# A change to a kernel

A Trainium2 kernel in raw Bass. Each change is traced through the code before it is run; then its result is given, and at the end why.

## The inputs

From the reference program:

~~~python
D_MODEL = 1024
BATCH = 1
SEQ = 1024
DEPTH = 1
DEC_BATCH = 8
DEC_SEQ = 1
PAST_LEN = 4096
PAGE_SIZE = 128
A_HEADS = 4
A_DH = 64
B_HEADS = 4
B_DH = 64
CMP_BLOCK = 64
SEL_BLOCK = 64
TOPK_BLOCKS = 16
WINDOW = 512
C_HEADS = 4
C_DK = 32
C_DV = 64
C_RANK = 16
GLA_TAU = 16.0
GLA_CHUNK = 64
M_HEADS = 4
M_DH = 64
N_BRANCH = 4
BRANCH_W = 256
N_GROUPS = 4
E_PER_GROUP = 4
N_EXPERTS = N_GROUPS * E_PER_GROUP
TOP_IN_GROUP = 2
D_EXPERT = 256
N_BUCKETS = 32
MAX_DIST = 128
QBLK = 128
EPS = 1e-6
BIG = 1e9
N_IN = sum(w for _, w in IN_LAYOUT)
kernel_name = 'hybrid_sb_nsa_gla_hmoe_step'
~~~

The reference program's inputs, by name, type and shape:

~~~text
x_prompt: float32 [1, 1024, 1024]
x_sample: float32 [8, 1, 1024]
mem_prompt: float32 [1, 256, 1024]
cache_sb_k: float32 [1, 320, 128, 4, 64]
cache_sb_v: float32 [1, 320, 128, 4, 64]
cache_nsa_cmp_k: float32 [1, 320, 128, 64]
cache_nsa_cmp_v: float32 [1, 320, 128, 64]
cache_nsa_sel_k: float32 [1, 320, 128, 64]
cache_nsa_sel_v: float32 [1, 320, 128, 64]
cache_nsa_win_k: float32 [1, 8, 512, 64]
cache_nsa_win_v: float32 [1, 8, 512, 64]
state_gla: float32 [1, 8, 4, 32, 64]
cache_mem_k: float32 [1, 8, 256, 4, 64]
cache_mem_v: float32 [1, 8, 256, 4, 64]
page_table: int32 [8, 32]
norm_mix_g: float32 [1, 1024]
norm_ffn_g: float32 [1, 1024]
norm_mem_g: float32 [1, 1024]
w_in: float32 [1, 1024, 6556]
gla_gate_up: float32 [1, 16, 128]
gla_gate_b: float32 [1, 128]
gla_norm_g: float32 [1, 64]
nsa_pe_k: float32 [1, 64, 64]
nsa_pe_v: float32 [1, 64, 64]
nsa_phi_k: float32 [1, 64, 64]
nsa_phi_v: float32 [1, 64, 64]
nsa_qn_g: float32 [1, 64]
nsa_kn_g: float32 [1, 3, 64]
mem_qn_g: float32 [1, 64]
mem_kn_g: float32 [1, 64]
w_mem_kv: float32 [1, 1024, 512]
w_branch: float32 [1, 4, 256, 1024]
w_out: float32 [1, 1024, 1024]
rel_bias: float32 [32, 4]
w_grp: float32 [1, 1024, 4]
b_grp: float32 [1, 4]
w_rt: float32 [1, 1024, 16]
b_rt: float32 [1, 16]
w_eg: float32 [1, 16, 1024, 256]
w_eu: float32 [1, 16, 1024, 256]
w_ed: float32 [1, 16, 256, 1024]
~~~

## The kernel

This version passes the check below. Parts that the changes do not touch are left out, as marked.

~~~python
import math
from contextlib import ExitStack
import numpy as np
import concourse.bass as bass
from concourse import mybir
F32 = mybir.dt.float32
F32R = mybir.dt.float32r
I32 = mybir.dt.int32
U32 = mybir.dt.uint32
ALU = mybir.AluOpType
ACT = mybir.ActivationFunctionType
AX = mybir.AxisListType
D = 1024
KD = D // 128
SEQ = 1024
NT = SEQ // 128
NB = 8
NCOL = SEQ + NB
# ... lines 19 to 23 left out
CH = 492
# ... lines 25 to 36 left out
def bucket(dist):
    n = np.maximum(dist, 0)
    nf = np.maximum(n, 1).astype(np.float32)
    large = 16 + (np.log(nf / np.float32(16)) / np.float32(math.log(8)) * np.float32(16)).astype(np.int32)
    return np.where(n < 16, n, np.minimum(large, 31))
def onehot(dist):
    row = np.where(dist < 0, 32, bucket(dist))
    return (np.arange(33).reshape((33,) + (1,) * dist.ndim) == row[None]).astype(np.float32)
# ... lines 45 to 47 left out
def shape_constants():
    p = np.arange(128)
# ... lines 50 to 59 left out
    c["bd256"] = 1.0 * ((a // 32) == (np.arange(256)[None, :] // 64))
    c["ind2"] = ((a // 64) == np.arange(2)[None, :]) / 64.0
    c["hcol"] = np.stack([p < 64, p >= 64], 1)
    c["eye88"] = 1.0 * np.broadcast_to((np.arange(64) // 8) == (np.arange(64) % 8), (128, 64))
# ... lines 64 to 69 left out
    c["blk4"] = 1.0 * (a == (np.arange(256)[None, :] // 64))
    c["pair"] = ((a // 2) == np.arange(64)[None, :]) / 64.0
    c["rep16"] = 1.0 * (a == (np.arange(64)[None, :] % 16))
    c["cbd"] = 1.0 * ((a // 16) == (np.arange(256)[None, :] // 64))
    c["restart"] = np.broadcast_to(1.0 * ((np.arange(128) % 32) != 31), (128, 128))
    c["expand"] = 1.0 * (a == (b // 2))
    c["jlti"] = 1.0 * (np.arange(64)[None, :] < a)
    forced = 1e9 * np.isin(np.arange(64), (0, 63)).astype(np.float64)
    c["forced"] = np.broadcast_to(forced, (128, 64))
    c["blk128"] = 1.0 * ((a % 32) == (np.arange(256)[None, :] // 64))
    c["onehot8"] = 1.0 * (a == (np.arange(1024)[None, :] // 128))
    t = np.arange(NT + 1)[None, :]
    valid = (t < NT) | (a < NB)
    c["iota"] = np.arange(128)[None, :] - 128.0
    c["slot_lo"] = 128.0 * np.arange(NSLOT + 1)[None, :]
    c["slot_id"] = 1.0 * np.arange(NSLOT)[None, :]
    c["valid"] = 1.0 * valid
    c["token"] = (t * 128 + a) * valid
    c["upto"] = 1.0 * (np.arange(NE)[None, :] <= np.arange(NE)[:, None]).reshape(1, -1)
    c["row"] = 1.0 * a
    c["strict3"] = 1.0 * (a > b)
    c["restart3"] = np.broadcast_to(1.0 * ((np.arange(256) % 32) != 31), (128, 256))
    at, out, cols = {}, [], 0
    for name, v in c.items():
        v = np.broadcast_to(v, (128, v.shape[1])).astype(np.float32)
        at[name] = (cols, v.shape[1])
        cols += v.shape[1]
        out.append(v)
    return at, np.ascontiguousarray(np.concatenate(out, 1))
def distance_onehots():
    p = np.arange(128)
    parts = [onehot(np.arange(OHC) - 1023)]
    r = np.arange(NSEL)[:, None]
    parts.append(onehot(np.where(r < 32, PAST - 32 * p[None] - r, np.where(p[None] == 0, 0, -1))).reshape(33, -1))
    r = np.arange(NWIN)[:, None]
    parts.append(onehot(np.where(r < 4, 512 - 4 * p[None] - r, np.where(p[None] == 0, 0, -1))).reshape(33, -1))
    parts.append(onehot(PAST - 64 * np.arange(64) - 63))
    parts.append(onehot(255 - np.arange(NEAR)))
    return np.ascontiguousarray(np.concatenate(parts, 1))
def row_offsets():
    p = np.arange(128)[:, None]
    return np.ascontiguousarray(np.concatenate([(p % 4) * 8 + np.arange(8)[None], p % 4], 1).astype(np.int32))
class Chain:
    def __init__(self, eng, sem):
        self.eng, self.sem, self.base, self.n = eng, sem, 0, 0
    def __call__(self, ins):
        self.n += 1
        ins.then_inc(self.sem, 1)
        self.eng.wait_ge(self.sem, self.base + self.n)
    def enter(self, i, per):
        self.start = self.base + self.n
        self.base, self.n, self.per = self.start + i * per, 0, per
    def leave(self, trips, unrolled=1):
        assert self.n == self.per * unrolled, f"chain {self.sem}: {self.n} steps in the body"
        self.base, self.n = self.start + trips * self.per, 0
CHAIN_V1, CHAIN_A1 = 11, 6
SMALL = 10240
def build(nc, I, O, consts_at, C_d, OH_d, RO_d, stages):
    ctx = ExitStack()
    with ctx:
        ctx.enter_context(nc.allow_non_contiguous_dma(reason="small gains and biases"))
        def sb(name, shape, dt=F32):
            return ctx.enter_context(nc.sbuf_tensor(name, shape, dt))
        def sem(name):
            live.append(nc.alloc_semaphore(name))
            return live[-1]
# ... lines 136 to 140 left out
        hT_d = nc.dram_tensor("hT_scratch", [128, KD, SEQ], F32).ap()
        srow_h = nc.dram_tensor("sample_rows", [NB, RW], F32)
        srow_d = srow_h.ap()
# ... lines 144 to 149 stand in the diff
        def K(name, r=128):
            a, w = consts_at[name]
            return cst[0:r, a:a + w] if a < c_early else late[0:r, a - c_early:a - c_early + w]
        eps = sb("eps", [128, 1])
        one = sb("one", [128, 1])
        g_mix, g_ffn, g_mem = sb("g_mix", [128, KD]), sb("g_ffn", [128, KD]), sb("g_mem", [128, KD])
        qn_gain = sb("qn_gain", [128, 640])
        kn_mem = sb("kn_mem", [128, 64])
        kn_cmp = sb("kn_cmp", [128, 64])
        g_gla = sb("g_gla", [128, 64])
        pe_kv = sb("pe_kv", [64, 2, 64])
        phi_kv = sb("phi_kv", [64, 2, 64])
        pe_mean = sb("pe_mean", [64, 2])
        gate_up = sb("gate_up", [16, 128])
        gate_b = sb("gate_b", [1, 128])
        tab = sb("tab", [33, 4])
        TT = sb("TT", [128, 8, SEQ])
        OT = sb("OT", [128, 8, NCOL])
        kmT = sb("kmT", [64, 2, 16])
        hT_s = sb("hT_s", [128, KD, NB])
        idx_all = sb("page_rows", [128, 9 * NB], I32)
        small = sb("small", [128, SMALL])
        ksum = small[:, SMALL - 1024:].rearrange("p (b n d) -> p b n d", b=NB, n=2)
        first_stages = ctx.enter_context(ExitStack())
        def sb1(name, shape):
            return first_stages.enter_context(nc.sbuf_tensor(name, shape, F32))
        VA = sb1("VA", [128, NT, 256])
# ... lines 177 to 180 left out
        arena = sb1("arena", [128, KD * NP1])
        W1 = arena[:, :].rearrange("p (j n) -> p j n", j=KD)
        wmem = TT[:, 0:4, :].rearrange("p a b -> p (a b)").rearrange("p (j n) -> p j n", j=KD)
        early = OT[:, 0:4, :].rearrange("p a b -> p (a b)")
# ... lines 185 to 189 left out
        late = arena[:, 0:late_w]
        cursor, room = [0], [small]
        def tmp(*dims, r=128):
            n = int(np.prod(dims))
            v = room[0][0:r, cursor[0]:cursor[0] + n]
            cursor[0] += n
            assert cursor[0] <= SMALL, cursor[0]
            if len(dims) == 2:
                return v.rearrange("p (a b) -> p a b", a=dims[0])
            if len(dims) == 3:
                return v.rearrange("p (a b c) -> p a b c", a=dims[0], b=dims[1])
            return v
# ... lines 202 to 230 left out
        km8 = TT[0:8, 5, :].rearrange("p (a b) -> p a b", a=8)
        oh8 = TT[0:8, 6, :].rearrange("p (a b) -> p a b", a=8)
        S0s = TT[:, 4, 0:512].rearrange("p (a b) -> p a b", a=8)
        S1s = TT[:, 4, 512:1024].rearrange("p (a b) -> p a b", a=8)
# ... lines 235 to 238 left out
        (c_in, w_in_s, x_in, hT_out, rows_out, kv_out, const_ready, rstd_ready, xn_ready, xn_tp, hts_first, hts_ready,
         kv_done, kv_p, proj_done, p_ready, sq_ready, ss_ready, r_ready, qn_ready, qn_tp, tt_evac, slots_ready,
# ... lines 241 to 243 left out
         ot_evac, pool_done, seT_done, seT_ready, supd_done, supd_used, sbd_ready, chA, chV, w_done, gla_out, head_in, win_out) = (
            sem(n) for n in (
                "c_in", "w_in_s", "x_in", "hT_out", "rows_out", "kv_out", "const_ready", "rstd_ready", "xn_ready",
                "xn_tp", "hts_first", "hts_ready", "kv_done", "kv_p", "proj_done", "p_ready", "sq_ready", "ss_ready", "r_ready",
                "qn_ready", "qn_tp", "tt_evac", "slots_ready", "kv_tp", "mk_ready", "km_done", "km_evac", "aT_tp",
                "aT_ready", "pre_done", "ln_ready", "sp_ready", "cum_done", "clip_ready", "exps_ready", "gl_ready",
                "att_done", "attm_ready", "upd_done", "sb_ready", "oc_done", "sa_ready", "sq2_ready", "s4_ready",
                "r4_ready", "er_ready", "oc_ready", "msc_done", "nmx_ready", "mp_ready", "mpt_tp", "mpt_evac",
# ... lines 252 to 257 stand in the diff
        W1_d = w_in.rearrange("(p j) n -> p j n", j=KD)
        x_p = I["x_prompt"][0]
        x_s = I["x_sample"][:, 0, :]
# ... lines 261 to 270 left out
        def _(sp_e):
            def load(dst, src, s=c_in):
                sp_e.dma_start(dst, src).then_inc(s, 16)
                if s is c_in:
                    CIN[0] += 16
# ... lines 276 to 279 left out
            load(x_first[1], mem_d[128:256, :], first_in[1])
            load(x_first[2][0:8, :], x_s, first_in[2])
            load(g_mix[:, :], I["norm_mix_g"][0].rearrange("(p j) -> p j", j=KD), head_in)
# ... lines 283 to 288 stand in the diff
            load(g_ffn[:, :], I["norm_ffn_g"][0].rearrange("(p j) -> p j", j=KD))
            for h in range(4):
# ... lines 291 to 296 left out
            for n, (a, b) in enumerate((("nsa_pe_k", "nsa_phi_k"), ("nsa_pe_v", "nsa_phi_v"))):
# ... lines 298 to 325 left out
            def tile(i, last=False):
                rows = bass.ds(i * 128, 128)
                sp_e.wait_ge(hts_ready, i + 4)
                sp_e.dma_start(hT_d[:, :, rows], hTs).then_inc(hT_out, 16)
                if not last:
                    sp_e.wait_ge(xn_ready, i + 4)
                    sp_e.dma_start(xt, x_p[bass.ds(i * 128 + 128, 128), :]).then_inc(x_in, 16)
                sp_e.wait_ge(p_ready, i * NCH + 2 * NCH)
                for c, o in ((SBK, 2), (SBV, 3)):
                    sp_e.dma_start(O[o][0, 0, rows].rearrange("t h d -> t (h d)"),
                                   P[:, c:c + 256]).then_inc(rows_out, 16)
                for c, o in ((KC, 4), (VC, 5), (VS, 7)):
                    sp_e.dma_start(O[o][0, 0, rows, :], P[:, c:c + 64]).then_inc(rows_out, 16)
                sp_e.wait_ge(qn_ready, i + 2)
                sp_e.dma_start(O[6][0, 0, rows, :], QN[:, QNS:QNS + 64]).then_inc(rows_out, 16)
            sp_e.wait_ge(sbd_ready, 8)
            load(O[21][0].rearrange("b h k v -> (h k) b v"), S1s, gla_out)
            with sp_e.Fori(0, NT - 1) as i:
# ... lines 344 to 358 left out
        def _(pool):
            def tile(i):
                for dst, src, w in ((VA, SBV, 256), (VSt, VS, 64), (VWt, VW, 64), (NGt, NG, 12)):
                    if dst is VA:
                        pool.wait_ge(p_ready, i * NCH + 2 * NCH)
                    nc.gpsimd.tensor_copy(dst[:, bass.ds(i, 1), :], P[:, None, src:src + w])
                pool.wait_ge(qn_ready, i + 2)
# ... lines 366 to 372 stand in the diff
            chain = Chain(act, chA)
            A = nc.scalar.activation
            def norm(k, R):
# ... lines 376 to 382 left out
                wait_min(act, xn_ready, k)
# ... lines 384 to 390 left out
            def mem_rows(u):
                act.wait_ge(kv_done, u + 1)
# ... lines 393 to 420 left out
            def tile(i, R, ahead=False, rows=False):
# ... lines 422 to 439 left out
                if i is not None:
                    cols = bass.ds(i * 128, 128)
                    act.wait_ge(qn_tp, m + 1)
                    A(TT[:, 0:8, cols], bank(0, 2).rearrange("p (a b) -> p a b", a=8), ACT.Copy)
# ... lines 444 to 450 left out
                if i is not None:
                    act.wait_ge(km_done, i + 1)
                    A(kmT[:, :, bass.ds(i * 2, 2)], bank(4)[0:64, 0:4].rearrange("p (a b) -> p a b", a=2),
# ... lines 454 to 471 left out
                if i is not None:
# ... lines 473 to 486 left out
                    A(OT[:, 4:8, cols], bank(7).rearrange("p (a b) -> p a b", a=4), ACT.Copy).then_inc(ot_evac, 1)
                else:
                    norm(k + 2, 128)
                    act.wait_ge(ot_tp, 1)
                    A(OT[:, 4:6, SEQ:NCOL], bank(7)[:, 0:256].rearrange("p (a b) -> p a b", a=2)[:, :, 0:8],
# ... lines 492 to 496 left out
            with act.Fori(0, NT - 2) as i:
# ... lines 498 to 503 left out
        def _(dve):
# ... lines 505 to 515 left out
            def normed_rows(k, R):
# ... lines 517 to 519 left out
                V.tensor_scalar(xn[0:R, :], x[0:R, :], rstd[0:R, :], None, ALU.mult).then_inc(xn_ready, 1)
            def norm(k, R, gain, used=None):
                normed_rows(k, R)
                dve.wait_ge(xn_tp, k + 1)
                if used is not None:
                    dve.wait_ge(kv_done, used)
# ... lines 526 to 540 left out
                V.tensor_tensor(rows, rows, kn_mem[:, None, :].broadcast_to([128, 4, 64]), ALU.mult).then_inc(mk_ready, 1)
            norm(0, 128, g_mem)
            norm(1, 128, g_mem, used=1)
# ... lines 544 to 549 stand in the diff
                    dve.wait_ge(hT_out, i * 16)
                dve.wait_ge(xn_tp, i + 4)
                for half in range(2):
# ... lines 553 to 556 left out
            def tile(i, R, ahead=False, rows=False):
# ... lines 558 to 572 left out
                def part(dst, src, r, n):
                    return V.tensor_tensor(QN[0:R, dst:dst + 64 * n].rearrange("p (a b) -> p a b", b=64),
                                           P[0:R, src:src + 64 * n].rearrange("p (a b) -> p a b", b=64),
                                           r10[0:R, r:r + n, None].broadcast_to([R, n, 64]), ALU.mult)
                part(QNB, NQ, 0, 4)
                part(QNM, MQ, 4, 4)
                part(QNS, KS, 8, 1)
                chain(part(QNW, KW, 9, 1))
# ... lines 581 to 669 left out
            with dve.Fori(0, NT - 2) as i:
# ... lines 671 to 676 left out
        def _(pe):
            MM, TR = nc.tensor.matmul, nc.tensor.transpose
            ident = K("ident")
            def transposes(k, R):
                pe.wait_ge(xn_ready, k + 1)
# ... lines 682 to 685 left out
            for u in range(2):
# ... lines 687 to 690 left out
                last.then_inc(kv_done, 1)
# ... lines 692 to 714 left out
            def project_sample(c):
# ... lines 716 to 719 left out
                for j in range(KD):
                    for s in range(2):
                        at = c * CH + s * (CH // 2)
                        last = MM(bank(PBANK[c])[64 * s:64 * s + NB, 0:CH // 2], hTs[:, j, 0:NB], W1[:, j, at:at + CH // 2],
                                  start=(j == 0), stop=(j == KD - 1), skip_group_check=True)
                last.then_inc(proj_done, 1)
            def tile(i, R, ahead=False):
# ... lines 727 to 734 left out
                if i is not None:
                    for n, c in enumerate((KC, VC)):
# ... lines 737 to 743 left out
                if i is not None:
                    pe.wait_ge(ot_evac, m)
                    for a, (src, c) in enumerate(((P, SBQ), (P, SBQ + 128), (P, SBK), (P, SBK + 128), (QN, 0),
# ... lines 747 to 828 left out
            with pe.Fori(0, NT - 1) as i:
# ... lines 830 to 834 left out
        def big(*dims, r=128):
            n = int(np.prod(dims))
            v = arena[0:r, acur[0]:acur[0] + n]
# ... lines 838 to 865 left out
        ring_at = acur[0]
# ... lines 867 to 870 left out
        cursor[0] = 0
        OH1 = small[0:33, 0:OH1W]
# ... lines 873 to 878 left out
        lcm, pcm, pcT = tmp(4, 16), tmp(4, 16), tmp(128, r=64)
        nmc = tmp(4)
# ... lines 881 to 900 stand in the diff
                 "pc_exp", "pc_ready", "pc_tp", "pc_evac", "oc2_done", "oB_ready", "o_read", "oc2_read", "oB_tp", "oB_evac", "ch2A", "ch2V",
                 "ch2P")
        S2 = {n: sem(n) for n in names}
        units = [(t, kb) for t in range(NT) for kb in range(t, -1, -1)]
# ... lines 905 to 911 left out
        @block.sync
        def _(sy):
# ... lines 914 to 923 stand in the diff
              .then_inc(S2["skew_in"], 16)
# ... lines 925 to 945 stand in the diff
            def softmax_queries(t):
                for a in range(2):
                    for hh in range(2):
                        r = slice(64 * hh, 64 * hh + 64)
                        last = G.tensor_copy(QBbd[t % 2][r, a, hh, :], TT[r, 4 + a, t * 128:t * 128 + 128])
                last.then_inc(S2["bdB"], 1)
            off_diagonal(QAbd[0]).then_inc(S2["bd_zero"], 1)
            for t in range(NT):
                cols = slice(t * 128, t * 128 + 128)
                if t >= 2:
                    pool.wait_ge(S2["z_done"], sum(1 for u in units if u[0] <= t - 2))
                for hh in range(2):
                    r = slice(64 * hh, 64 * hh + 64)
                    last = G.tensor_scalar(QAbd[t % 2][r, :, hh, :], TT[r, 0:2, cols], 0.125, None, ALU.mult)
                last.then_inc(S2["bdA"], 1)
                if not t:
                    for b in (QAbd[1], QBbd[0], QBbd[1]):
                        last = off_diagonal(b)
                    last.then_inc(S2["bd_zero"], 1)
# ... lines 965 to 995 stand in the diff
            ident = K("ident")
            lookups = [(4 * j, OH1[:, 1856 - 64 * j:1984 - 64 * j]) for j in range(30)]
            lookups += [(120 + 4 * r, OH1[:, OHC + 128 * r:OHC + 128 * r + 128]) for r in range(NSEL - 1)]
            lookups += [(120 + 4 * (NSEL - 1 + r), OH2[:, 128 * r:128 * r + 128]) for r in range(NWIN + 1)]
            def biases(x):
                if x in (2, 4):
                    pe.wait_ge(S2["oh2_in"], 16)
                    if x == 4:
                        pe.wait_ge(S2["near_ready"], 1)
# ... lines 1005 to 1008 left out
                    last.then_inc(S2["near_ps"], 1)
                if x == 6:
                    pe.wait_ge(S2["near_ready"], 2)
                    for n in range(2):
                        last = MM(bank(7)[0:64, n:n + 1], pe_kv[:, n, :], ind_col, start=True, stop=True)
                    last.then_inc(S2["pm_done"], 1)
                if x == 7:
                    pe.wait_ge(S2["oh_in"], 16)
                    o = 128 + 128 * NWIN
                    MM(bank(6)[0:4, 320:384], tab[:, :], OH2[:, o:o + 64], start=True, stop=True)
                if 7 <= x < 15:
                    for at, rows in lookups[(x - 7) * 9:(x - 7) * 9 + 9]:
                        last = MM(bank(6)[:, at:at + 4], rows, tab[:, :], start=True, stop=True)
                    if x == 14:
                        last.then_inc(S2["bias_ps"], 1)
                if x == 9:
                    pe.wait_ge(S2["km2_ready"], 1)
                    for n in range(2):
                        last = MM(bank(7)[0:16, 64 * n:64 * n + 64], kmT[:, n, :], phi_kv[:, n, :], start=True, stop=True)
                    last.then_inc(S2["kc_done"], 1)
# ... lines 1029 to 1033 left out
            for x in range(len(units) + 3):
                u = x - 1
                if x == 4:
                    pe.wait_ge(S2["c2_in"], 16)
                biases(x)
                if x < len(units):
                    t, kb = units[x]
                    z = zbank(x)
                    pe.wait_ge(S2["bdA"], t + 1)
                    if x >= 3:
                        pe.wait_ge(S2["a_ready"], x - 2)
                    for a in range(2):
                        last = MM(z[:, a * 256:a * 256 + 256], TT[:, 2 + a, kb * 128:kb * 128 + 128],
# ... lines 1047 to 1053 left out
                if 0 <= v < len(units):
                    t, kb = units[v]
                    pe.wait_ge(S2["spA_ready"], v + 1)
                    last = MM(zbank(v), K("negtri"), spu[v % 2], start=False, stop=True, skip_group_check=True)
                    if kb < t:
                        pe.wait_ge(S2["R_ready"], v)
# ... lines 1060 to 1063 left out
                if 0 <= w:
                    t, kb = units[w]
# ... lines 1066 to 1073 left out
                    last.then_inc(S2["av_done"], 1)
            pe.wait_ge(S2["oA_evac"], NT)
            pe.wait_ge(S2["kc_ready"], 1)
            for j in range(len(jobs) + 3):
                if j < len(jobs):
                    t, h, kind = jobs[j]
                    k0, n = span(t, kind)
                    pe.wait_ge(S2["bdB"], t + 1)
                    if j >= 2:
                        pe.wait_ge(S2["s_ready"], j - 1)
                    for c in range(0, n * 128, 512):
                        w = min(512, n * 128 - c)
                        last = MM(bank(2 * (j % 2), 2)[:, c:c + w], QBbd[t % 2][:, h // 2, h % 2, :],
                                  TT[:, 6 + kind, k0 * 128 + c:k0 * 128 + c + w], start=True, stop=True)
# ... lines 1088 to 1134 left out
        def _(act):
# ... lines 1136 to 1139 left out
            for u in range(len(units) + 2):
                if u == 10:
                    act.wait_ge(S2["kc_done"], 1)
# ... lines 1143 to 1145 left out
                if u < len(units):
# ... lines 1147 to 1154 left out
                if 0 <= v < len(units):
                    act.wait_ge(S2["tri_done"], v + 1)
                    if v >= 2:
                        act.wait_ge(S2["av_done"], v - 1)
                    A(au[v % 2], zbank(v), ACT.Exp).then_inc(S2["a_ready"], 1)
                w = u - 2
                if 0 <= w and units[w][1] == 0:
                    t = units[w][0]
                    act.wait_ge(S2["av_done"], w + 1)
                    A(OT[:, 0:2, t * 128:t * 128 + 128], bank(2 + t % 2)[:, 0:256].rearrange("p (a b) -> p a b", a=2),
                      ACT.Copy).then_inc(S2["oA_evac"], 1)
            for j in range(len(jobs) + 3):
# ... lines 1167 to 1185 left out
                if t >= 1 and step == (4 if t < NT else 2):
                    act.wait_ge(S2["oB_tp"], t)
                    A(OT[:, 2:4, (t - 1) * 128:t * 128], bank(7)[:, 0:256].rearrange("p (a b) -> p a b", a=2),
# ... lines 1189 to 1193 left out
                    act.wait_ge(S2["pc_tp"], t + 1)
                    A(pcT, bank(7)[0:64, 64:192], ACT.Copy).then_inc(S2["pc_evac"], 1)
        @block.vector
# ... lines 1197 to 1211 stand in the diff
            def biases(u):
                if u in (2, 4):
                    n = u // 2
                    dve.wait_ge(S2["near_ps"], n)
                    V.tensor_copy(near[:, u - 2:u, :], PS[:, 3072:4096].rearrange("p (h x) -> p h x", h=2)[:, :, 0:NEAR]).then_inc(S2["near_ready"], 1)
                if u == 7:
                    dve.wait_ge(S2["pm_done"], 1)
# ... lines 1219 to 1221 left out
                    last.then_inc(S2["km2_ready"], 1)
# ... lines 1223 to 1232 left out
                if u == 16:
                    dve.wait_ge(S2["bias_ps"], 1)
# ... lines 1235 to 1238 left out
                    V.tensor_copy(bcmp[0:4, :], bank(6)[0:4, 320:384]).then_inc(S2["bias_ready"], 1)
                if u == 18:
                    dve.wait_ge(S2["skew_in"], 16)
# ... lines 1242 to 1245 left out
            for u in range(len(units) + 2):
                if u == 7:
                    dve.wait_ge(S2["c2_in"], 16)
                biases(u)
                if u < len(units):
                    t, kb = units[u]
# ... lines 1252 to 1257 left out
                    if kb == t:
                        V.tensor_copy(Rsum[u % 3], spu[u % 2]).then_inc(S2["R_ready"], 1)
                    else:
                        dve.wait_ge(S2["R_ready"], u)
                        V.tensor_tensor(Rsum[u % 3], Rsum[(u - 1) % 3], spu[u % 2], ALU.add).then_inc(S2["R_ready"], 1)
# ... lines 1263 to 1269 stand in the diff
                    k0, n = span(t, kind)
                    dve.wait_ge(S2["sc_done"], j + 1)
                    if j >= 2:
# ... lines 1273 to 1315 left out
        NR, NKR, NVR, NKT = 32, 3, 5, 5
        tpool = [TT[:, :, :].rearrange("p a b -> p (a b)"), 0]
# ... lines 1318 to 1335 left out
        cursor[0] = 0
# ... lines 1337 to 1352 left out
        assert cursor[0] <= SMALL - 1024, cursor[0]
        score_rows = [v[:, :, :].rearrange("p a b -> p (a b)") for v in (VSt, VWt, KWt)] + [tmp(512), tmp(128)]
        assert cursor[0] <= SMALL - 1024, cursor[0]
        KT = [VA[:, 2 * n:2 * n + 2, :].rearrange("p a b -> p (a b)") for n in range(4)]
# ... lines 1357 to 1362 left out
        S3 = {n: sem("samples_" + n) for n in names}
        ks_in = [sem(f"sel_k_in{n}") for n in range(NKR)]
        vs_in = [sem(f"sel_v_in{n}") for n in range(NB)]
        krow_in = [sem(f"samples_krow_in{n}") for n in range(2)]
        vrow_in = [sem(f"samples_vrow_in{n}") for n in range(NB)]
# ... lines 1368 to 1372 left out
        def _(sy):
# ... lines 1374 to 1376 left out
            sy.dma_start(gall.rearrange("p (b g) -> p b g", b=NB), bass.AP(srow_h, RG, [[0, 128], [RW, NB], [1, 12]]))\
              .then_inc(S3["gall_in"], 16)
            def key_rows(b):
                def load(dst, src):
                    sy.dma_start(dst, src).then_inc(krow_in[b % 2], 16)
# ... lines 1382 to 1390 left out
            def value_rows(b):
                def load(dst, src):
                    sy.dma_start(dst, src).then_inc(vrow_in[b], 16)
# ... lines 1394 to 1411 left out
        def _(pool):
            G = nc.gpsimd
            for x in Ks + Vs[0:NVR]:
                G.memset(x[:, NR, :], 0.0)
            for x in WK + WV[0:NVR]:
                G.memset(x[:, 4, :], 0.0)
            G.memset(OT[:, 0:2, SEQ:NCOL], 0.0)
            G.memset(qpair, 0.0).then_inc(S3["zeroS"], 1)
            pool.wait_ge(S3["zeroS"], 1)
            def gather(dst, n, b, s):
                G.indirect_dma_start(dst[:, 0:NR, :].rearrange("p a b -> p (a b)"), None, sel_caches[n],
                                     bass.IndirectOffsetOnAxis(ap=idx_all.bitcast(U32)[:, 9 * b + 8:9 * b + 9], axis=0)).then_inc(s, 16)
# ... lines 1424 to 1438 left out
        def _(pe):
# ... lines 1440 to 1466 left out
            def columns(b, g):
                at = NKT * (b // 4) + g
                pe.wait_ge(S3["row_evac"], b * NKT + g + 1)
                if at >= 2:
                    pe.wait_ge(S3["sel_used"], at - 1)
# ... lines 1472 to 1555 left out
        def _(act):
# ... lines 1557 to 1559 left out
            def turned(b):
                for g in range(NKT):
                    i = b * NKT + g
                    act.wait_ge(S3["kt_tp"], i + 1)
                    src, dst = bank(1 + i % 2), KT[i % 4]
                    if g == NKT - 1:
                        src, dst = src[0:64, 0:128], dst[0:64, 0:128]
                    A(dst, src, ACT.Copy).then_inc(S3["kt_evac"], 1)
# ... lines 1568 to 1611 left out
        def _(dve):
# ... lines 1613 to 1629 left out
            def sel_keys(quad):
                for g in range(NKT):
                    at = NKT * quad + g
                    dve.wait_ge(S3["row_tp"], at + 1)
# ... lines 1634 to 1742 left out
        TC = NCOL // 3
# ... lines 1744 to 1761 left out
        cursor[0] = 0
# ... lines 1763 to 1771 left out
        hT_in = [sem(f"hT_in{c}") for c in range(4)]
        gate_in = [sem(f"gate_in{n}") for n in range(2)]
        k_in, v_in = ([sem(f"{x}_page_in{n}") for n in range(3)] for x in "kv")
        q_in = [sem(f"q_in{n}") for n in range(2)]
        (gu_done, sg_ready, mrg_done, mtmp_ready, xhigh_ready, xlow_ready, whigh_ready, wlow_ready, c3_in, kA_used, vA_used, z_ready,
         lab_ready, suf_ready, X_done, w_ready, aA_ready, om_ready, oT_done, oaT_ready, w0_in, U0_done, ps_zero, wout0_in, chV3, chA3) = (
            sem("gates_" + n) for n in ("gu_done", "sg_ready", "mrg_done", "mtmp_ready", "xhigh_ready", "xlow_ready", "whigh_ready", "wlow_ready",
# ... lines 1779 to 1794 left out
        def _(sy):
            def load(w):
                j, n = w // 4, w % 4
                if w >= 2:
                    sy.wait_ge(gu_done, 3 * (w - 1))
                sy.dma_start(wgate[w % 2][:, :, :], W1_d[:, :, NP1 + n * D + j * 128:NP1 + n * D + j * 128 + 128]).then_inc(gate_in[w % 2], 16)
                sy.dma_start(wbr[w % 2], br_d[n][:, :, j * 128:j * 128 + 128]).then_inc(gate_in[w % 2], 16)
# ... lines 1802 to 1813 left out
            for n, name in enumerate(("strict3", "restart3", "blk128")):
                a, w = consts_at[name]
                dst = (strict3, restart3, blk128)[n]
                sy.dma_start(dst, C_d[:, a:a + w]).then_inc(c3_in, 16)
# ... lines 1818 to 1829 left out
        def _(pool):
            G = nc.gpsimd
            def keys(g):
                if g >= 3:
                    pool.wait_ge(kA_used, g - 2)
                G.indirect_dma_start(kring[g % 3], None, sbk, bass.IndirectOffsetOnAxis(
                    ap=idx_all.bitcast(U32)[:, 9 * (g // 8) + g % 8:9 * (g // 8) + g % 8 + 1], axis=0)).then_inc(k_in[g % 3], 16)
            def values(g):
                if g >= 3:
                    pool.wait_ge(vA_used, g - 2)
                G.indirect_dma_start(vring[g % 3], None, sbv, bass.IndirectOffsetOnAxis(
                    ap=idx_all.bitcast(U32)[:, 9 * (g // 8) + g % 8:9 * (g // 8) + g % 8 + 1], axis=0)).then_inc(v_in[g % 3], 16)
# ... lines 1842 to 1846 left out
        def _(pe):
# ... lines 1848 to 1871 left out
            for u in range(NU):
# ... lines 1873 to 1882 left out
                G, U = bank(u % 3)[:, 0:TC], bank(3 + u % 2)[:, 0:TC]
# ... lines 1884 to 1954 left out
        def _(dve):
# ... lines 1956 to 2001 left out
            for u in range(NU):
                w, c = u // 3, u % 3
                j, n = w // 4, w % 4
                U = bank(3 + u % 2)[:, 0:TC]
                dst = mT[:, j:j + 1, c * TC:c * TC + TC]
# ... lines 2007 to 2009 left out
                if n == 0:
                    V.tensor_tensor(dst, sgm[u % 2][:, None, :], U[:, None, :], ALU.mult).then_inc(mrg_done, 1)
                else:
# ... lines 2013 to 2016 left out
                    V.tensor_tensor(dst, dst, mtmp[:, None, :], ALU.add).then_inc(mrg_done, 1)
# ... lines 2018 to 2034 left out
        arena = sb("arena_last", [128, KD * NP1])
# ... lines 2036 to 2046 left out
        cursor[0], room[0] = 0, arena[:, KD * NP1 - SMALL:KD * NP1]
# ... lines 2048 to 2063 left out
        before = tmp(128)
# ... lines 2065 to 2068 left out
        nsl, csum, base = tmp(NE), tmp(NE), tmp(NE)
# ... lines 2070 to 2079 left out
        S4 = {n: sem(n) for n in NM4}
        xm_out = [sem(f"xm_out{n}") for n in range(2)]
        wout_in = [sem(f"w_out_in{n}") for n in range(KD - 3)]
# ... lines 2083 to 2278 left out
            chain(V.tensor_scalar(eslot, eslot, 128.0, RC("row"), ALU.mult, ALU.add))
# ... lines 2280 to 2303 left out
        cursor[0], room[0] = 0, small
# ... lines 2305 to 2317 left out
        S5 = {n: sem(n) for n in NM5}
        rows_in = [sem(f"rows_in{n}") for n in range(NBUF)]
        gu_in = [sem(f"gu_in{n}") for n in range(NBUF)]
        dn_in = [sem(f"dn_in{n}") for n in range(NBUF)]
        o_out = [sem(f"o_out{n}") for n in range(2)]
        back_in = [sem(f"back_in{n}") for n in range(NGB)]
# ... lines 2324 to 2328 left out
        def _(sy):
            dst = slots_d.rearrange("(s p) d -> p s d", p=128)
            with sy.Fori(0, NQ5) as q:
                for n, at in enumerate((q * 4, q * 4 + 1, q * 4 + 2, q * 4 + 3)):
                    sy.wait_ge(S5["o_ready5"], q * 4 + (n + 1))
                    sy.dma_start(dst[:, bass.ds(at, 1), :], orows[n % 2][:, None, :]).then_inc(o_out[n % 2], 16)
            for t in range(NTS):
                sy.wait_ge(S5["row_done"], 2 * (t + 1))
                dst = O[0][0, t * 128:t * 128 + 128, :] if t < NT else O[1][:, 0, :]
                sy.dma_start(dst, x2[0:R_(t), t, :]).then_inc(S5["y_out"], 16)
            sy.wait_ge(S5["y_out"], 16 * NTS)
        @block.gpsimd
        def _(pool):
            G = nc.gpsimd
# ... lines 2343 to 2348 left out
            def gather(dst, src, idx, s, limit=None):
                skip = {} if limit is None else dict(bounds_check=limit, oob_is_err=False)
                G.indirect_dma_start(dst, None, src, bass.IndirectOffsetOnAxis(ap=idx.bitcast(U32), axis=0), **skip).then_inc(s, 16)
            def slot(q, n, first=False):
# ... lines 2353 to 2355 left out
                G.tensor_copy(idx5[n][:, None, :], slotI[:, bass.ds(q * 4 + n, 1), :]).then_inc(S5["idx_set"], 1)
# ... lines 2357 to 2378 left out
        def _(pe):
            MM, TR = nc.tensor.matmul, nc.tensor.transpose
            ident = K("ident")
            def wait(s, v):
                at = v if isinstance(v, int) else pe.snap(v)
                pe.wait_ge(S5["zero5"], 1)
                pe.wait_ge(s, at)
# ... lines 2386 to 2516 left out
def kernel(**inputs):
# ... lines 2518 to 2520 left out
    at, table = shape_constants()
# ... lines 2522 to 2529 left out
~~~

## The check

Each version is built for the chip and then run in the instruction-level simulator with its race detector on. The run must end, and the outputs must be finite and agree with the reference within bounds. A version can fail by a data race, a semaphore race, a deadlock, NaN or inf, wrong values, a read of memory that it has not written, or a refusal by the build. The simulator fills memory that was never written with NaN and refuses most reads of bytes that still belong to an earlier tile.

## Change 1, to the kernel above

~~~diff
--- before.py
+++ after.py
@@ -144,6 +144,7 @@
         skew_d = nc.dram_tensor("near_bias", [128, 4, NEAR], F32)
         osam_d = nc.dram_tensor("sample_branch_rows", [NB, 1024], F32).ap()
         xm_d = nc.dram_tensor("normed_rows", [NCOL, D], F32).ap()
+        sums_d = nc.dram_tensor("block_sums", [128, 2, 512], F32).ap()
         slots_d = nc.dram_tensor("slot_rows", [NSLOT * 128, D], F32).ap()
         c_early, c_late = consts_at["negones"][0], consts_at["onehot8"][0]
         cst = sb("cst", [128, c_early])
@@ -252,6 +253,13 @@
                 "mo_done", "om_ready", "ot_tp", "ot_evac", "pool_done", "seT_done", "seT_ready", "supd_done",
                 "supd_used", "sbd_ready", "chA", "chV", "w_done", "gla_out", "head_in", "win_out"))
         first_in = [sem(f"first_in{n}") for n in range(3)]
+        pt_in, idx_ready, cmp_half, sums_out = (sem(n) for n in ("pt_in", "idx_ready", "cmp_half", "sums_out"))
+        cmp_in = [sem(f"cmp_in{n}") for n in range(2)]
+        cmp_caches = [I[n][0].rearrange("n (s r) d -> (n s) (r d)", r=32) for n in ("cache_nsa_cmp_k", "cache_nsa_cmp_v")]
+        cmp_set = [TT[:, 0:4, 512:1024], OT[:, 4:8, 512:1024]]
+        idxf = OT[:, 7, 256:256 + NB]
+        idx_pt = OT[:, 7, 264:264 + NB].bitcast(I32)
+        idx_c = OT[:, 7, 272:272 + 9].bitcast(I32)
         w_chunk_in = [sem(f"w_chunk_in{n}") for n in range(5)]
         x_first = [xt, OT[:, 4, 0:SEQ], OT[:, 5, 0:SEQ]]
         w_in = I["w_in"][0]
@@ -283,6 +291,9 @@
             load(kn_mem[:, :], I["mem_kn_g"][0:1].broadcast_to([128, 64]), head_in)
             for c in range(NCH):
                 load(W1[:, :, c * CH:c * CH + CH], W1_d[:, :, c * CH:c * CH + CH], w_chunk_in[c])
+            load(idx_c, RO_d, pt_in)
+            for s in range(4):
+                load(idx_pt[s:128:4, :], I["page_table"].rearrange("b j -> j b"), pt_in)
             sp_e.wait_ge(xn_ready, 1)
             load(xt, x_p[0:128, :], x_in)
             load(TT[0:8, 6, :], C_d[0:8, c_late:c_late + 1024])
@@ -366,7 +377,40 @@
                 nc.gpsimd.tensor_copy(KWt[:, bass.ds(i, 1), :], QN[:, None, QNW:QNW + 64]).then_inc(pool_done, 1)
             nc.gpsimd.memset(NGt[:, :, :], 0.0).then_inc(pool_done, 1)
             pool.wait_ge(pool_done, 1)
-            with pool.Fori(0, NT) as i:
+            G = nc.gpsimd
+            def cmp_gather(g):
+                if g >= 2:
+                    pool.wait_ge(cmp_half, 5 * (g - 1))
+                for q in range(4):
+                    G.indirect_dma_start(cmp_set[g % 2][:, q, :], None, cmp_caches[g % 2][:, 512 * q:512 * q + 512],
+                                         bass.IndirectOffsetOnAxis(ap=idx_all.bitcast(U32)[:, 9 * (g // 2) + 8:9 * (g // 2) + 9], axis=0))\
+                     .then_inc(cmp_in[g % 2], 16)
+            def cmp_sum(g):
+                x = cmp_set[g % 2]
+                pool.wait_ge(cmp_in[g % 2], 64 * (g // 2 + 1))
+                at = 512 + 64 * (g % 8)
+                for n, (dst, a, b) in enumerate(((x[:, 0:2, :], x[:, 0:2, :], x[:, 2:4, :]), (x[:, 0, :], x[:, 0, :], x[:, 1, :]),
+                                                 (x[:, 0, 0:256], x[:, 0, 0:256], x[:, 0, 256:512]),
+                                                 (x[:, 0, 0:128], x[:, 0, 0:128], x[:, 0, 128:256]),
+                                                 (TT[:, 7 - g // 8, at:at + 64], x[:, 0, 0:64], x[:, 0, 64:128]))):
+                    G.tensor_tensor(dst, a, b, ALU.add).then_inc(cmp_half, 1)
+                    pool.wait_ge(cmp_half, 5 * g + n + 1)
+            pool.wait_ge(idx_ready, 1)
+            pool.wait_ge(kv_done, 2)
+            pool.wait_ge(xn_ready, 3)
+            cmp_gather(0)
+            cmp_gather(1)
+            for part in range(4):
+                if part:
+                    tile(part - 1)
+                for g in range(4 * part, 4 * part + 4):
+                    cmp_sum(g)
+                    if g + 2 < 2 * NB:
+                        cmp_gather(g + 2)
+            for a in range(2):
+                pool.dma_start(sums_d[:, a, :], TT[:, 7 - a, 512:1024]).then_inc(sums_out, 16)
+            pool.wait_ge(sums_out, 32)
+            with pool.Fori(3, NT) as i:
                 tile(i)
         @block.scalar
         def _(act):
@@ -544,6 +588,15 @@
             mem_keys(0)
             norm(2, NB, g_mix, used=2)
             mem_keys(1)
+            dve.wait_ge(pt_in, 80)
+            chain(V.tensor_scalar(idxf, idx_pt, 32.0, None, ALU.mult))
+            for b in range(NB):
+                last = V.tensor_scalar(idx_all[:, 9 * b:9 * b + 8], idx_c[:, 0:8], idxf[:, b:b + 1], None, ALU.add)
+            chain(last)
+            chain(V.tensor_scalar(idxf, idx_pt, 4.0, None, ALU.mult))
+            for b in range(NB):
+                last = V.tensor_scalar(idx_all[:, 9 * b + 8:9 * b + 9], idx_c[:, 8:9], idxf[:, b:b + 1], None, ALU.add)
+            last.then_inc(idx_ready, 1)
             def normed(i, R):
                 dve.wait_ge(proj_done, (i + 1) * NCH)
                 if not (isinstance(i, int) and i == 0):
@@ -881,20 +934,8 @@
         gB = tmp(NT, 12)
         oBs, oB2, oB3 = tmp(256), tmp(256), tmp(256)
         cursor[0] += 128
-        idxf = tmp(NB)
-        idx_pt = small[:, cursor[0]:cursor[0] + NB].bitcast(I32)
-        idx_c = small[:, cursor[0] + NB:cursor[0] + NB + 9].bitcast(I32)
-        cursor[0] += NB + 9
         assert cursor[0] <= SMALL - 1024
-        cring = [small[:, 2048 * n:2048 * n + 2048] for n in range(3)]
-        cmp_caches = [I[n][0].rearrange("n (s r) d -> (n s) (r d)", r=32) for n in ("cache_nsa_cmp_k", "cache_nsa_cmp_v")]
-        NCA = 6
-        late_ring = [arena[:, ring_at + 2048 * n:ring_at + 2048 * n + 2048] for n in range(2)]
-        cmp_buf = lambda g: cring[g % 3] if g < NCA else late_ring[g % 2]
-        cmp_in = [sem(f"cmp_in{n}") for n in range(5)]
-        cmp_sem = lambda g: cmp_in[g % 3] if g < NCA else cmp_in[3 + g % 2]
-        cmp_turn = lambda g: g // 3 + 1 if g < NCA else (g - NCA) // 2 + 1
-        names = ("pt_in", "idx_ready", "cmp_half", "c2_in", "oh_in", "oh2_in", "near_ps", "near_ready", "skew_out", "skew_in", "bias_ps", "bias_used", "bias_ready", "pm_done", "pm_ready", "km2_ready", "kc_done",
+        names = ("pt_in", "c2_in", "oh_in", "oh2_in", "near_ps", "near_ready", "skew_out", "skew_in", "bias_ps", "bias_used", "bias_ready", "pm_done", "pm_ready", "km2_ready", "kc_done",
                  "kc_sq", "kc_r", "kc_n", "kc_tp", "kc_ready", "bd_zero", "bdA", "bdB", "z_done", "l_ready", "spA_ready",
                  "tri_done", "a_ready", "R_ready", "av_done", "oA_evac", "sc_done",
                  "s_ready", "p_ready2", "pt_tp", "pt_evac", "o_done", "gB_e", "gB_ready", "lc_done", "lc_ready",
@@ -914,10 +955,7 @@
             sy.dma_start(late, C_d[:, c_early:c_late]).then_inc(S2["c2_in"], 16)
             sy.dma_start(OH2, OH_d[:, OH1W:]).then_inc(S2["oh2_in"], 16)
             sy.dma_start(OH1, OH_d[:, 0:OH1W]).then_inc(S2["oh_in"], 16)
-            sy.dma_start(idx_c, RO_d).then_inc(S2["pt_in"], 16)
-            for s in range(4):
-                sy.dma_start(idx_pt[s:128:4, :], I["page_table"].rearrange("b j -> j b")).then_inc(S2["pt_in"], 16)
-            sy.wait_ge(S2["near_ready"], 2)
+            sy.dma_start(small[:, SMALL - 1024:], sums_d.rearrange("p a x -> p (a x)")).then_inc(S2["pt_in"], 16)
             sy.dma_start(skew_d.ap(), near).then_inc(S2["skew_out"], 16)
             sy.wait_ge(S2["skew_out"], 16)
             sy.dma_start(BS[:, :, 768:1024], bass.AP(skew_d, 127, [[4 * NEAR - 1, 128], [NEAR, 4], [1, 256]]))\
@@ -925,21 +963,6 @@
         @block.gpsimd
         def _(pool):
             G = nc.gpsimd
-            def cmp_gather(g):
-                if 3 <= g < NCA or g >= NCA + 2:
-                    pool.wait_ge(S2["cmp_half"], 5 * (g - (2 if g < NCA else 1)))
-                G.indirect_dma_start(cmp_buf(g), None, cmp_caches[g % 2],
-                                     bass.IndirectOffsetOnAxis(ap=idx_all.bitcast(U32)[:, 9 * (g // 2) + 8:9 * (g // 2) + 9], axis=0))\
-                 .then_inc(cmp_sem(g), 16)
-            def cmp_sum(g):
-                x = cmp_buf(g)
-                pool.wait_ge(cmp_sem(g), 16 * cmp_turn(g))
-                for n, w in enumerate((1024, 512, 256, 128, 64)):
-                    dst = x[:, 0:w] if w > 64 else ksum[:, g // 2, g % 2, :]
-                    G.tensor_tensor(dst, x[:, 0:w], x[:, w:2 * w], ALU.add).then_inc(S2["cmp_half"], 1)
-                    pool.wait_ge(S2["cmp_half"], 5 * g + n + 1)
-            CMP_AT = (0, 0, 0, 0, 0, 0, 4, 2)
-            CMP_LATE = (0, 2, 1, 1, 1, 1, 2, 2)
             def off_diagonal(b):
                 G.memset(b[64:128, :, 0, :], 0.0)
                 return G.memset(b[0:64, :, 1, :], 0.0)
@@ -965,31 +988,12 @@
                 if t == 2:
                     softmax_queries(0)
                     softmax_queries(1)
-                first = sum(CMP_AT[0:t])
-                if CMP_AT[t]:
-                    pool.wait_ge(S2["bdA"], t + 1)
-                    pool.wait_ge(S2["idx_ready"], 1)
-                    pool.wait_ge(S2["bias_ps"], 1)
-                for g0 in range(first, first + CMP_AT[t], 2):
-                    for g in (g0, g0 + 1):
-                        cmp_gather(g)
-                    for g in (g0, g0 + 1):
-                        pool.wait_ge(cmp_sem(g), 16 * cmp_turn(g))
-                    for g in (g0, g0 + 1):
-                        cmp_sum(g)
             for t in range(NT):
                 if t >= 2:
                     pool.wait_ge(S2["sc_done"], 8 * (t - 1))
                     pool.wait_ge(S2["lc_done"], t - 1)
                     softmax_queries(t)
-                if t:
-                    pool.wait_ge(S2["bdB"], t + 1)
-                    if t == 1:
-                        pool.wait_ge(S2["av_done"], len(units))
-                        pool.wait_ge(S2["R_ready"], len(units))
-                    for g in range(NCA + sum(CMP_LATE[0:t]), NCA + sum(CMP_LATE[0:t + 1])):
-                        cmp_gather(g)
-                        cmp_sum(g)
+            pool.wait_ge(S2["pt_in"], 16)
         @block.tensor
         def _(pe):
             MM, TR = nc.tensor.matmul, nc.tensor.transpose
@@ -1197,15 +1201,6 @@
         def _(dve):
             V = nc.vector
             chain = Chain(dve, S2["ch2V"])
-            dve.wait_ge(S2["pt_in"], 80)
-            chain(V.tensor_scalar(idxf, idx_pt, 32.0, None, ALU.mult))
-            for b in range(NB):
-                last = V.tensor_scalar(idx_all[:, 9 * b:9 * b + 8], idx_c[:, 0:8], idxf[:, b:b + 1], None, ALU.add)
-            chain(last)
-            chain(V.tensor_scalar(idxf, idx_pt, 4.0, None, ALU.mult))
-            for b in range(NB):
-                last = V.tensor_scalar(idx_all[:, 9 * b + 8:9 * b + 9], idx_c[:, 8:9], idxf[:, b:b + 1], None, ALU.add)
-            last.then_inc(S2["idx_ready"], 1)
             dve.wait_ge(S2["gB_e"], 1)
             chain(V.tensor_scalar(gB[:, :, :], gB[:, :, :], 1.0, None, ALU.add))
             chain(V.reciprocal(gB[:, :, :], gB[:, :, :]))
@@ -1263,7 +1258,6 @@
             dve.wait_ge(S2["bias_ready"], 1)
             def heads(ap):
                 return ap.rearrange("p (a b) -> p a b", b=64)
-            dve.wait_ge(S2["cmp_half"], 5 * NCA)
             for j in range(len(jobs) + 3):
                 if j < len(jobs):
                     t, h, kind = jobs[j]
~~~

### Trace

1. The diff, in order:
   - DRAM: new `sums_d`, [128, 2, 512].
   - Stage 1 names: `pt_in`, `idx_ready`, `cmp_half`, `sums_out`, `cmp_in[0..1]`; `cmp_set` in TT[:, 0:4, 512:1024] and OT[:, 4:8, 512:1024]; `idxf`, `idx_pt`, `idx_c` in OT[:, 7, 256:281].
   - Stage 1 SP: five index loads on `pt_in`.
   - Stage 1 Pool: gathers and folding sums between tiles 0 to 2, results to TT[:, 7] and TT[:, 6], columns 512:1024, then to `sums_d`; the loop starts at 3.
   - Stage 1 DVE: builds `idx_all`.
   - Stage 2 names: index temporaries, rings and three semaphore names go.
   - Stage 2 SP: index loads go, `sy.wait_ge(S2["near_ready"], 2)` goes, a load of the sums into `small[:, SMALL - 1024:]` comes.
   - Stage 2 Pool: gather and sum code goes; a wait on `pt_in` 16 comes.
   - Stage 2 DVE: index arithmetic and the `cmp_half` wait go.

2. Index loads. `load(idx_c, RO_d, pt_in)` plus four strided loads give 5 × 16 = 80, and DVE has `dve.wait_ge(pt_in, 80)`, the full total. `idx_c` has 9 columns, 272:281, and RO_d has 8 + 1 columns. These bytes lie in OT row 7, outside `x_first` (rows 4 and 5). `s is c_in` is false for them, so CIN does not change. Could OT's ordinary writer hit them early? ACT writes `OT[:, 4:8, cols]`, reaching columns 256:384 at tile 2, while DVE's index work comes in its program before its tile work. The printed lines show no conflict.

3. `idx_all` values. DVE multiplies by 32 and chains, writes 8 columns for 8 batches, chains, multiplies by 4, chains, then writes column 9b+8. The last write increments `idx_ready`; Pool waits for 1. The arithmetic is the removed stage 2 block, unchanged. These chain steps stand before the Fori bodies, and `enter` takes `self.base + self.n`, so the counts carry over.

4. Gather counts. Each `cmp_gather(g)` issues four DMAs, 64 on `cmp_in[g % 2]`, and `cmp_sum(g)` waits for `64 * (g // 2 + 1)`.
   - g = 0 waits for 64 and g = 2 for 128; g = 14 waits for 512 after eight turns.
   - Gather g = 2 first waits `cmp_half` 5, which cmp_sum(0) reaches; g = 15 waits 70, which cmp_sum(13) reaches.
   - So two turns on one semaphore never overlap, although the four DMAs of one turn do share it; only the full 64 is waited for.
   - `cmp_half` is waited at 5g + n + 1 after each add.

5. Folding. q0,q1 + q2,q3 gives 1024 columns; q0 + q1 gives 512; then 256, 128 and 64. The last goes to TT[:, 7 - g // 8, 512 + 64(g % 8)]. g = 0 gives TT[:, 7, 512:576] and g = 15 gives TT[:, 6, 960:1024]. In `sums_d`, slot g is 64g, that is b·128 + n·64, the layout of `ksum` with (b n d). The order agrees.

6. Is `cmp_set` free when gathered into? TT[:, 0:4] is `wmem`, read until `kv_done` 2, which Pool awaits. OT rows 4 and 5 hold `x_first[1]` and `x_first[2]`, read last by the row scaling that increments `xn_ready` to 3; Pool awaits 3. Tiles 0 to 3 write TT, and OT rows 4 to 7, in columns 0:512 only.
   Can tile 4 write columns 512:640 early? It needs a new QN. Pool's tile(3) reads QN only after `sums_out` 32. The DVE wait on `pool_done` that should close this lies in left-out lines, so that edge is not printed.
   `TT[0:8, 6, :]` is also loaded as `oh8`. Its readers are left out; Pool first writes row 6 at g = 8, after its tile(1), which waits for `p_ready` 3 NCH. This is not settled by printed lines.

7. Is the sliced source `cmp_caches[...][:, 512 * q:512 * q + 512]` legal for an indirect gather? Columns 512q of a 2048-wide row are in bounds. The Trainium skill does not say how the builder treats a column offset in that source, so a refusal is possible but not shown.

8. Pool and SP in stage 1: any cycle? SP issues the index loads before its `xn_ready` 1 wait. DVE's index work follows `mem_keys(1)` and needs only those loads. Pool's tiles 0 to 2 come between sums that need nothing from later tiles. No cycle appears. The `sums_d` stores follow completed adds, and `sums_out` 32 is awaited before the stage ends.

9. Stage 2 sums load. `small[:, SMALL - 1024:]` is `ksum`. The stage 2 temporaries are asserted to end at SMALL - 1024. The load increments `S2["pt_in"]` to 16 and Pool waits for 16. The removed names `idx_ready` and `cmp_half` have no remaining use in the printed stage 2 lines. The removed ring buffers leave with their `bias_ps` and `av_done` waits, which protected only those rings.

10. Stage 2 SP, the skew path. What orders the read of `near` now? The queue reads: load `late`, load OH2, load OH1, load sums, then
   `sy.dma_start(skew_d.ap(), near).then_inc(S2["skew_out"], 16)`.
   The writer of `near` is DVE: `V.tensor_copy(near[:, u - 2:u, :], ...).then_inc(S2["near_ready"], 1)`, at u = 2 and u = 4. In the old code `near_ready` 2 stood between them. In the new code nothing printed does.

11. Could an earlier, left-out wait on the same queue cover it? DVE waits for `near_ps`, which PE raises at x = 2 after `pe.wait_ge(S2["oh2_in"], 16)`. That load of OH2 is issued on this very SP queue, just ahead. A wait for `near_ready` 2 before the OH2 load could never be met, and none stands between that load and the skew store. So no left-out line of this queue can order the store.

12. Do the other semaphores help? `skew_out` is raised by the store and only gates the read back. `skew_in` gates DVE at u = 18, long after its writes of `near`, so it does not hold the writes back either. The DMA page's warning fits: engines consume their queues without waiting on semaphores, and any wait must be on the issuing sequencer. The DMA read of `near` and DVE's two writes therefore have no edge in either direction.

13. What the store meets in time: PE cannot start its x = 2 lookups before OH2 lands, and DVE copies only after that; SP issues the store straight behind its loads. So the store reads `near` before or during the writes. The bias would also be wrong or unwritten, but the unordered pair comes first, on every schedule.

14. Weighing. The gather counts, folding and index building close; two stage 1 edges rest on left-out lines, and the sliced gather source carries some risk of a refusal. The missing `near_ready` wait is certain: the store to `skew_d` reads SBUF that DVE writes with no order. The forecast is a data race on `near`; stale or unwritten bias values would follow behind it.

Verdict before the run: it fails with a data race (chance of passing: 4 in 100).

### Result

The version was refused by the build.

~~~text
AssertionError: indirect_dma_start: the indexed AP [[2048, 1280], [1, 512]] (in_ when in_offset is given, out when out_offset is given) must be contiguous. The chip reads each indexed row at base + index * (product of the sizes after the offset axis) and ignores the AP's strides. Index a contiguous view instead, for example flatten the tensor and multiply the indices by the real row stride.
  line 2521, in kernel: build(nc, aps, outs, at, aps["shape_table"], aps["distance_table"], aps["row_table"], None)
  line 369, in build: @block.gpsimd
  line 401, in _: cmp_gather(0)
  line 385, in cmp_gather: G.indirect_dma_start(cmp_set[g % 2][:, q, :], None, cmp_caches[g % 2][:, 512 * q:512 * q + 512],
~~~

## Trying a fix

The message refuses the source view [[2048, 1280], [1, 512]]: rows of 512 elements at a stride of 2048. `cmp_caches[g % 2][:, 512 * q:512 * q + 512]` in `cmp_gather` makes it, and the chip would step 512 per index. A repair needs contiguous rows and matching indices. Columns 9b to 9b+7 of `idx_all` hold 32·page + 8·(p % 4) + k, exactly the row of eighth k in a view of 256-element rows. Eight gathers therefore need no new index storage and raise 8 × 16 = 128 per turn. Behind it lies the missing `near_ready` wait of steps 10 to 13, restored before the skew store. The name string `"pt_in"` is also allocated in both stages; the first is made distinct in case names must be unique.

~~~diff
--- before.py
+++ after.py
@@ -254,7 +254,7 @@
                 "supd_used", "sbd_ready", "chA", "chV", "w_done", "gla_out", "head_in", "win_out"))
         first_in = [sem(f"first_in{n}") for n in range(3)]
-        pt_in, idx_ready, cmp_half, sums_out = (sem(n) for n in ("pt_in", "idx_ready", "cmp_half", "sums_out"))
+        pt_in, idx_ready, cmp_half, sums_out = (sem(n) for n in ("stage1_pt_in", "idx_ready", "cmp_half", "sums_out"))
         cmp_in = [sem(f"cmp_in{n}") for n in range(2)]
-        cmp_caches = [I[n][0].rearrange("n (s r) d -> (n s) (r d)", r=32) for n in ("cache_nsa_cmp_k", "cache_nsa_cmp_v")]
+        cmp_caches = [I[n][0].rearrange("n (s r) d -> (n s) (r d)", r=4) for n in ("cache_nsa_cmp_k", "cache_nsa_cmp_v")]
         cmp_set = [TT[:, 0:4, 512:1024], OT[:, 4:8, 512:1024]]
         idxf = OT[:, 7, 256:256 + NB]
@@ -382,11 +382,11 @@
                 if g >= 2:
                     pool.wait_ge(cmp_half, 5 * (g - 1))
-                for q in range(4):
-                    G.indirect_dma_start(cmp_set[g % 2][:, q, :], None, cmp_caches[g % 2][:, 512 * q:512 * q + 512],
-                                         bass.IndirectOffsetOnAxis(ap=idx_all.bitcast(U32)[:, 9 * (g // 2) + 8:9 * (g // 2) + 9], axis=0))\
+                for q in range(8):
+                    G.indirect_dma_start(cmp_set[g % 2][:, q // 2, 256 * (q % 2):256 * (q % 2) + 256], None, cmp_caches[g % 2],
+                                         bass.IndirectOffsetOnAxis(ap=idx_all.bitcast(U32)[:, 9 * (g // 2) + q:9 * (g // 2) + q + 1], axis=0))\
                      .then_inc(cmp_in[g % 2], 16)
             def cmp_sum(g):
                 x = cmp_set[g % 2]
-                pool.wait_ge(cmp_in[g % 2], 64 * (g // 2 + 1))
+                pool.wait_ge(cmp_in[g % 2], 128 * (g // 2 + 1))
                 at = 512 + 64 * (g % 8)
                 for n, (dst, a, b) in enumerate(((x[:, 0:2, :], x[:, 0:2, :], x[:, 2:4, :]), (x[:, 0, :], x[:, 0, :], x[:, 1, :]),
@@ -957,4 +957,5 @@
             sy.dma_start(OH1, OH_d[:, 0:OH1W]).then_inc(S2["oh_in"], 16)
             sy.dma_start(small[:, SMALL - 1024:], sums_d.rearrange("p a x -> p (a x)")).then_inc(S2["pt_in"], 16)
+            sy.wait_ge(S2["near_ready"], 2)
             sy.dma_start(skew_d.ap(), near).then_inc(S2["skew_out"], 16)
             sy.wait_ge(S2["skew_out"], 16)
~~~

Each source is now a whole contiguous view, and the eight pieces fill the same bytes that the four quarters filled, so the folding stays right. The turn's wait matches 128, reaching 1024 at g = 14 and 15. `near` is ordered again before its store. What remains are stage 1 edges on left-out lines: reuse of TT rows 5 to 7 and OT columns 512:1024, and DVE's wait on `pool_done`. A race there is the main risk. Chance of passing: 66 in 100.

The patched version passed the check.

The patch cures the fault: the build accepts the whole contiguous view, and the outputs agree. It gives up four 512-element gathers per turn for eight of 256, and again holds the skew store until `near_ready` 2. By the same arithmetic a view with `r=8` plus 32 columns of quarter indices should also do. No run tested the restored wait or the new name alone, and the patched version was not run on a chip. The forecast's "TT rows 5 to 7" should omit row 5: `cmp_set` takes rows 0 to 3, the sums rows 6 and 7.

## Why change 1 failed

The rule comes from the message: the indexed AP of an indirect DMA must be contiguous, because a row is found from the index and the product of the sizes after the offset axis, while the AP's strides are ignored. In the kernel before, `cmp_gather` indexed the whole `cmp_caches[g % 2]`, so row step and row size agreed.

Steps 10 to 13 give the rule for `near`: a DMA waits only where its issuing queue waits. `sy.wait_ge(S2["near_ready"], 2)` protected the skew store before the change. The build stopped before any run could show that race.

On a chip. The build refuses this version, so no program exists and nothing reaches a chip.

The trace in hindsight. Step 7 went wrong. It asked the right question of the right line but tested only bounds ("columns 512q of a 2048-wide row are in bounds") and left it as "a refusal is possible but not shown". Legality for an indexed operand also turns on how an index becomes an address, and the gathers of the passing kernel whose sources are printed take them without a column slice. Step 14 then ranked the run-time fault first, although any refusal precedes every run.

Steps 10 to 12 hold on the printed lines: nothing orders the skew store against DVE's writes of `near`. Step 13 claims more than that: its "the store reads `near` before or during the writes" is likely but not forced, since without an edge the store could also read after them. The patched version has the wait and passed, but no run had the gather mended and the wait missing, so the race was never shown. Step 13's "on every schedule" is likewise not run.

Steps 1 and 9 passed over the name `"pt_in"`, which the change gives to a stage 1 semaphore while stage 2 keeps it in `names`, without asking whether two semaphores may share a name. Whether that alone fails is not run.

To carry over. When a change alters the indexed AP of an indirect DMA, the source of a gather or the destination of a scatter, check that it is still contiguous. For a column slice, compare the row step with the product of the sizes after the offset axis; if they differ, the build refuses it, ahead of any race found elsewhere.
